# A change to a kernel

A Trainium2 kernel in Tile. Each change is traced through the code before it is run; then its result is given, and at the end why.

## The inputs

From the reference program:

~~~python
D_MODEL = 2048
BATCH = 1
SEQ = 256
DEPTH = 2
HEAD_DIM = 64
N_Q_HEADS = 16
N_KV_HEADS = 4
GQA_GROUP = N_Q_HEADS // N_KV_HEADS
ATTN_WIDTH = N_Q_HEADS * HEAD_DIM
KV_WIDTH = N_KV_HEADS * HEAD_DIM
WINDOW = 128
BLOCK = 128
SSM_WIDTH = D_MODEL // 2
SSM_GROUP_CH = 16
SSM_GROUPS = SSM_WIDTH // SSM_GROUP_CH
SSM_STATE = 64
DT_MIN = 1e-3
DT_MAX = 1e-1
D_FF = -(-8 * D_MODEL // (3 * 256)) * 256
OFF_Q = 0
OFF_K = OFF_Q + ATTN_WIDTH
OFF_V = OFF_K + KV_WIDTH
OFF_U = OFF_V + KV_WIDTH
OFF_G = OFF_U + SSM_WIDTH
IN_WIDTH = OFF_G + 2 * D_MODEL
RMS_EPS = 1e-6
kernel_name = "hybrid_swa_sink_s5_gated_block"
~~~

The reference program's inputs, by name, type and shape:

~~~text
x: float32 [1, 256, 2048]
norm_mix_g: float32 [2, 2048]
w_in: float32 [2, 2048, 6656]
gate_bias: float32 [2, 4096]
q_norm_g: float32 [2, 64]
k_norm_g: float32 [2, 64]
attn_sinks: float32 [2, 16]
ssm_lambda_re: float32 [2, 64, 64]
ssm_lambda_im: float32 [2, 64, 64]
ssm_log_dt: float32 [2, 64]
ssm_b_re: float32 [2, 64, 64, 16]
ssm_b_im: float32 [2, 64, 64, 16]
ssm_c_re: float32 [2, 64, 16, 64]
ssm_c_im: float32 [2, 64, 16, 64]
ssm_d: float32 [2, 1024]
ssm_glu_w: float32 [2, 1024, 1024]
ssm_glu_b: float32 [2, 1024]
w_attn_branch: float32 [2, 1024, 2048]
w_ssm_branch: float32 [2, 1024, 2048]
w_out: float32 [2, 2048, 2048]
norm_ffn_g: float32 [2, 2048]
w_ffn_in: float32 [2, 2048, 11264]
w_ffn_out: float32 [2, 5632, 2048]
~~~

## The kernel

This version passes the check below.

~~~python
import math
from contextlib import ExitStack
import numpy as np
import concourse.bass as bass
import concourse.tile as tile
from concourse import mybir
from concourse.masks import make_identity
F32 = mybir.dt.float32
F32R = mybir.dt.float32r
I32 = mybir.dt.int32
AF = mybir.ActivationFunctionType
ALU = mybir.AluOpType
AX = mybir.AxisListType
PSUM = bass.MemoryType.PSUM
P = 128
T = 256
D = 2048
L = 2
KT = D // P
DFF = 5632
FT = DFF // P
EPS = 1e-6
MASKED = -1e30
MAGIC = 12582912.0
CSLICE = 8
PARAMS = (
    ("norm_mix_g", 32),
    ("lam_re", 64),
    ("lam_im", 64),
    ("log_dt", 64),
    ("norm_ffn_g", 32),
    ("gate_bias", 64),
    ("glu_b", 16),
    ("d_skip", 16),
    ("qk_g", 4),
    ("sinks", 32),
)
FPARTS = (16, 16, 12)
DK = 4
SK = 4
class Weights:
    LOADS, PARTS = 4, 4
    def __init__(self, nc, pool):
        self.nc = nc
        self.pool = pool
        self.pieces = []
        self.raw = {}
        self.ready = {}
        self.n_loaded = 0
        self.n_split = 0
    def add(self, src, k0, k1):
        first = len(self.pieces)
        self.pieces += [src[:, k : min(k + SK, k1), :] for k in range(k0, k1, SK)]
        return range(first, len(self.pieces))
    def load(self, upto):
        while self.n_loaded <= min(upto, len(self.pieces) - 1):
            i = self.n_loaded
            src = self.pieces[i]
            w = self.pool.tile([P, SK, 256], F32, name=f"w32_{i}", tag="w32", bufs=self.LOADS)
            self.nc.sync.dma_start(w[:, : src.shape[1], :], src)
            self.raw[i] = (w, src.shape[1])
            self.n_loaded += 1
    def split(self, upto):
        nc = self.nc
        while self.n_split <= min(upto, len(self.pieces) - 1):
            i = self.n_split
            self.load(i)
            w, m = self.raw.pop(i)
            hi = self.pool.tile([P, SK, 256], F32R, name=f"whi_{i}", tag="whi", bufs=self.PARTS)
            lo = self.pool.tile([P, SK, 256], F32R, name=f"wlo_{i}", tag="wlo", bufs=self.PARTS)
            nc.scalar.copy(hi[:, :m, :], w[:, :m, :])
            nc.vector.tensor_sub(lo[:, :m, :], w[:, :m, :], hi[:, :m, :].bitcast(F32))
            self.ready[i] = (hi, lo, m)
            self.n_split += 1
    def get(self, i):
        self.split(i + self.PARTS - 2)
        self.load(i + self.PARTS - 2 + self.LOADS)
        return self.ready.pop(i)
class Clock:
    def __init__(self):
        self.now = 0
        self.jobs = {}
    def later(self, n, fn, *args):
        self.jobs.setdefault(self.now + max(n, 1), []).append((fn, args))
    def stages(self, n, gen, step=1):
        def go():
            if next(gen, "end") != "end":
                self.later(step, go)
        self.later(n, go)
    def tick(self):
        self.now += 1
        for fn, args in self.jobs.pop(self.now, []):
            fn(*args)
    def flush(self):
        while self.jobs:
            self.tick()
def build(ctx, tc, a, out):
    nc = tc.nc
    v, s, g, pe = nc.vector, nc.scalar, nc.gpsimd, nc.tensor
    ctx.enter_context(tc.manual_schedule())
    cst = ctx.enter_context(tc.tile_pool(name="cst", bufs=1))
    wp = ctx.enter_context(tc.tile_pool(name="wp", bufs=2))
    big = ctx.enter_context(tc.tile_pool(name="big", bufs=1))
    tmp = ctx.enter_context(tc.tile_pool(name="tmp", bufs=1))
    accp = ctx.enter_context(tc.tile_pool(name="accp", bufs=2, space=PSUM))
    auxp = ctx.enter_context(tc.tile_pool(name="auxp", bufs=4, space=PSUM))
    drp = ctx.enter_context(tc.tile_pool(name="drp", bufs=1, space=bass.MemoryType.DRAM))
    uid = [0]
    def nm(x):
        uid[0] += 1
        return f"{x}_{uid[0]}"
    def p8(x, shape, dt=F32):
        return big.tile(shape, dt, name=nm(x), tag="p8", bufs=8)
    def p32(x, shape, dt=F32):
        return big.tile(shape, dt, name=nm(x), tag="p32", bufs=2)
    def t2(x, shape=None, dt=F32):
        return tmp.tile(shape or [P, 2, T], dt, name=nm(x), tag="t2", bufs=7)
    def aux(x, shape=None):
        return auxp.tile(shape or [P, 512], F32, name=nm(x), tag="aux", bufs=4)
    ck = Clock()
    later, stages = ck.later, ck.stages
    W = Weights(nc, wp)
    plan = {}
    w_in, w_glu, w_ab, w_sb, w_o, w_fi, w_fo = (a[n] for n in ("w_in", "w_glu", "w_ab", "w_sb", "w_out", "w_fi", "w_fo"))
    def want(key, src, k0=0, k1=None):
        plan[key] = W.add(src, k0, src.shape[1] if k1 is None else k1)
    for l in range(L):
        for i in (6, 7, 8, 9, 4, 5, 0, 1, 2, 3, *range(10, 18)):
            want((l, "in", i), w_in[l, i])
        for i in range(8):
            want((l, "ab", i), w_ab[l, i])
        for i in range(18, 26):
            want((l, "in", i), w_in[l, i])
        for i in range(4):
            want((l, "glu", i), w_glu[l, i])
        for i in range(8):
            want((l, "sb", i), w_sb[l, i])
        for i in range(8):
            want((l, "o", i), w_o[l, i])
        f0 = 0
        for part, nf in enumerate(FPARTS):
            for i in range(f0 // 2, (f0 + nf) // 2):
                want((l, "fg", i), w_fi[l, i])
                want((l, "fu", i), w_fi[l, 22 + i])
            for i in range(8):
                want((l, "fo", part, i), w_fo[l, i], f0, f0 + nf)
            f0 += nf
    x_dram = a["x"].rearrange("(k p) t -> p k t", p=P)
    xs = [p8("x", [P, 8, T]) for _ in range(2)]
    for i in range(8):
        nc.sync.dma_start(xs[i // 4][:, 2 * (i % 4) : 2 * (i % 4) + 2, :], x_dram[:, 2 * i : 2 * i + 2, :])
        if i % 2 == 0:
            W.load(i // 2)
    ones = cst.tile([P, P], F32, name="ones")
    g.memset(ones, 1.0 / D)
    eps = cst.tile([P, 1], F32, name="eps")
    g.memset(eps, EPS)
    NC = L * 32
    params = cst.tile([P, sum(n for _, n in PARAMS)], F32, name="params")
    s.dma_start(params, a["params"])
    par, c0 = {}, 0
    for name, n in PARAMS:
        par[name] = params[:, c0 : c0 + n]
        c0 += n
    lam_r, lam_i, ldt, sinks = (par[n] for n in ("lam_re", "lam_im", "log_dt", "sinks"))
    g_mix, g_ffn, gate_b, glu_b, d_skip, qkg = (
        par[n].rearrange("p (l k) -> p l k", l=L) for n in ("norm_mix_g", "norm_ffn_g", "gate_bias", "glu_b", "d_skip", "qk_g")
    )
    ident = cst.tile([P, P], F32, name="ident")
    make_identity(nc, ident)
    blk = cst.tile([P, P], F32, name="blk")
    g.memset(blk, 0.0)
    g.memset(blk[0:64, 0:64], 1.0 / 64)
    g.memset(blk[64:128, 64:128], 1.0 / 64)
    ndist = cst.tile([P, 3, P], F32, name="ndist")
    for k, base in ((0, 0), (1, -P), (2, 0)):
        nd = ndist[:, k, :]
        g.iota(nd, pattern=[[1, P]], base=base, channel_multiplier=-1, allow_small_or_imprecise_dtypes=True)
        if base == 0:
            g.affine_select(out=nd, in_=nd, compare_op=ALU.is_ge, fill=MASKED, base=0, pattern=[[-1, P]], channel_multiplier=1)
        else:
            g.affine_select(out=nd, in_=nd, compare_op=ALU.is_gt, fill=MASKED, base=0, pattern=[[1, P]], channel_multiplier=-1)
    def slab(key, rhs, wide):
        ps = accp.tile([P, 2, 512], F32, name=nm("acc"), tag="acc", bufs=2)
        pieces = plan[key]
        k = 0
        for i in pieces:
            hi, lo, m = W.get(i)
            for j in range(m):
                x = rhs(k)
                end = i == pieces[-1] and j == m - 1
                for t in range(2):
                    wh, wl = (w[:, j, t * P : t * P + P] for w in (hi, lo))
                    if wide:
                        mm = [(ps[:, t, :], wh, x.rearrange("p a t -> p (a t)")), (ps[:, t, T:], wl, x[:, 0, :])]
                        if k > 0:
                            mm.reverse()
                    else:
                        mm = [(ps[:, t, :T], wh, x[:, 0, :]), (ps[:, t, :T], wh, x[:, 1, :]), (ps[:, t, :T], wl, x[:, 0, :])]
                    for n, (o, w, r) in enumerate(mm):
                        pe.matmul(o, w, r, start=k == 0 and n == 0, stop=end and n == len(mm) - 1, skip_group_check=True)
                k += 1
            ck.tick()
        return ps
    def joined(ps, x="j"):
        t = t2(x)
        v.tensor_reduce(t, ps.rearrange("p s (a t) -> p s t a", a=2), axis=AX.X, op=ALU.add)
        return t
    def over(r):
        return r.unsqueeze(1).to_broadcast([P, 2, T])
    def split(hi, lo, src):
        s.copy(hi, src)
        v.tensor_sub(lo, src, hi.bitcast(F32))
    table = [None]
    def tables(name):
        if table[0] != name:
            s.preload_act_table_set(name)
            table[0] = name
    def sigmoid(o, i, **kw):
        tables("sigmoid_and_others")
        s.activation(o, i, AF.Sigmoid, **kw)
    def rsqrt(y, ps, shape):
        tables("natural_log_exp_and_others")
        y0 = t2("rs0", shape)
        s.activation(y0, ps, AF.Ln, bias=eps[:, 0:1])
        s.activation(y0, y0, AF.Exp, scale=-0.5)
        e = t2("rs1", shape)
        v.scalar_tensor_tensor(e, ps, EPS, y0, ALU.add, ALU.mult)
        v.scalar_tensor_tensor(e, e, -0.5, y0, ALU.mult, ALU.mult)
        v.scalar_tensor_tensor(y, e, 1.5, y0, ALU.add, ALU.mult)
    class Norm:
        def __init__(self, gain, first=False):
            self.gain = gain
            self.first = first
            self.h = p32("h", [P, KT, 2, T], F32R)
            self.acc = tmp.tile([P, 2, T], F32, name=nm("ssq"), tag="ssq", bufs=1)
            self.r = tmp.tile([P, T], F32, name=nm("rms"), tag="rms", bufs=2)
        def feed(self, i, x):
            for r in range(2):
                k = 2 * i + r
                gk = self.gain[:, k : k + 1]
                hi, lo = self.h[:, k, 0, :], self.h[:, k, 1, :]
                s.activation(hi, x[:, r, :], AF.Copy, scale=gk)
                v.scalar_tensor_tensor(lo, x[:, r, :], gk, hi.bitcast(F32), ALU.mult, ALU.subtract)
            q = self.acc if i == 0 else t2("sq")
            e = g if self.first else v
            s.activation(q, x, AF.Square)
            if i > 0:
                e.tensor_add(self.acc, self.acc, q)
        def finish(self):
            ps = aux("ms")[:, :T]
            for r in range(2):
                pe.matmul(ps, ones, self.acc[:, r, :], start=r == 0, stop=r == 1)
            rsqrt(self.r, ps, [P, T])
        def rhs(self, k):
            return self.h[:, k, :, :]
    norm = Norm(g_mix[:, 0], first=True)
    W.split(0)
    for i in range(8):
        norm.feed(i, xs[i // 4][:, 2 * (i % 4) : 2 * (i % 4) + 2, :])
        if i % 4 == 1:
            W.split(i // 4 + 1)
    pmask = cst.tile([P, 2], F32, name="pmask")
    def vexp(dst, x, w):
        n, r, q = w
        v.tensor_scalar(dst, x, -103.9, 88.7, ALU.max, ALU.min)
        yield
        v.tensor_scalar(n, dst, math.log2(math.e), MAGIC, ALU.mult, ALU.add)
        yield
        v.tensor_scalar_sub(n, n, MAGIC)
        yield
        v.scalar_tensor_tensor(r, n, -0.693359375, dst, ALU.mult, ALU.add)
        yield
        v.scalar_tensor_tensor(r, n, 2.12194440e-4, r, ALU.mult, ALU.add)
        yield
        v.tensor_scalar_mul(q, r, 1.9875691500e-4)
        yield
        for c in (1.3981999507e-3, 8.3334519073e-3, 4.1665795894e-2, 1.6666665459e-1, 5.0000001201e-1):
            v.scalar_tensor_tensor(q, q, c, r, ALU.add, ALU.mult)
            yield
        v.scalar_tensor_tensor(q, q, 1.0, r, ALU.add, ALU.mult)
        yield
        v.tensor_scalar_add(dst, q, 1.0)
        yield
        half = r
        v.tensor_scalar(half, n, 0.5, MAGIC, ALU.mult, ALU.add)
        yield
        v.tensor_scalar_sub(half, half, MAGIC)
        yield
        v.tensor_sub(n, n, half)
        yield
        for m in (half, n):
            v.tensor_scalar(m, m, 127.0, 8388608.0, ALU.add, ALU.mult)
            yield
            v.tensor_copy(q.bitcast(I32), m)
            yield
            v.tensor_mul(dst, dst, q)
            yield
    def vsincos(sn, cs, x, w):
        n, r, z, q, m = w
        v.tensor_scalar(n, x, 2.0 / math.pi, MAGIC, ALU.mult, ALU.add)
        yield
        v.tensor_scalar_sub(n, n, MAGIC)
        yield
        v.scalar_tensor_tensor(r, n, -1.5703125, x, ALU.mult, ALU.add)
        yield
        v.scalar_tensor_tensor(r, n, -4.837512969970703125e-4, r, ALU.mult, ALU.add)
        yield
        v.scalar_tensor_tensor(r, n, -7.54978995489188216e-8, r, ALU.mult, ALU.add)
        yield
        v.tensor_mul(z, r, r)
        yield
        v.tensor_scalar_mul(q, z, -1.9515295891e-4)
        yield
        v.scalar_tensor_tensor(q, q, 8.3321608736e-3, z, ALU.add, ALU.mult)
        yield
        v.scalar_tensor_tensor(q, q, -1.6666654611e-1, z, ALU.add, ALU.mult)
        yield
        v.tensor_mul(q, q, r)
        yield
        v.tensor_add(sn, q, r)
        yield
        v.tensor_scalar_mul(q, z, 2.443315711809948e-5)
        yield
        v.scalar_tensor_tensor(q, q, -1.388731625493765e-3, z, ALU.add, ALU.mult)
        yield
        v.scalar_tensor_tensor(q, q, 4.166664568298827e-2, z, ALU.add, ALU.mult)
        yield
        v.scalar_tensor_tensor(q, q, -0.5, z, ALU.add, ALU.mult)
        yield
        v.tensor_scalar_add(cs, q, 1.0)
        yield
        h, b = r, z
        v.tensor_scalar(h, n, 0.5, -0.25, ALU.mult, ALU.add)
        yield
        v.tensor_scalar_add(h, h, MAGIC)
        yield
        v.tensor_scalar_sub(h, h, MAGIC)
        yield
        v.scalar_tensor_tensor(m, h, -2.0, n, ALU.mult, ALU.add)
        yield
        v.tensor_scalar(b, h, 0.5, -0.25, ALU.mult, ALU.add)
        yield
        v.tensor_scalar_add(b, b, MAGIC)
        yield
        v.tensor_scalar_sub(b, b, MAGIC)
        yield
        v.scalar_tensor_tensor(b, b, -2.0, h, ALU.mult, ALU.add)
        yield
        v.tensor_scalar(b, b, -2.0, 1.0, ALU.mult, ALU.add)
        yield
        om = n
        v.tensor_scalar(om, m, -1.0, 1.0, ALU.mult, ALU.add)
        yield
        v.tensor_mul(h, sn, om)
        yield
        v.tensor_mul(q, cs, m)
        yield
        v.tensor_mul(sn, sn, m)
        yield
        v.tensor_mul(cs, cs, om)
        yield
        v.tensor_sub(cs, cs, sn)
        yield
        v.tensor_add(sn, h, q)
        yield
        v.tensor_mul(cs, cs, b)
        yield
        v.tensor_mul(sn, sn, b)
        yield
    qg = cst.tile([P, L], F32, name="qg")
    a_r, a_i, f_r, f_i, n_ai = (cst.tile([P, NC], F32, name=x) for x in ("a_r", "a_i", "f_r", "f_i", "n_ai"))
    scan_c = cst.tile([P, L, 2, 2, 32], F32, name="scan_c")
    def coefficients():
        v.tensor_reduce(pmask, ident.rearrange("p (q g h) -> p g q h", g=2, h=16), axis=AX.XY, op=ALU.add)
        v.tensor_scalar_mul(qg, qkg[:, :, 0], 0.125)
        ww = p8("cw", [P, 11, NC])
        w = [ww[:, i, :] for i in range(8)]
        dt, mag, th = (ww[:, i, :] for i in range(8, 11))
        yield from vexp(dt, ldt, w[:3])
        v.tensor_mul(mag, lam_r, dt)
        v.tensor_mul(th, lam_i, dt)
        chains = [vexp(mag, mag, w[:3]), vsincos(a_i, a_r, th, w[3:8])]
        while chains:
            chains = [c for c in chains if next(c, "end") != "end"]
            yield
        den, p, q, ar1, p2, q2 = w[:6]
        v.tensor_mul(a_r, a_r, mag)
        v.tensor_mul(a_i, a_i, mag)
        v.tensor_mul(den, lam_r, lam_r)
        v.tensor_scalar_sub(ar1, a_r, 1.0)
        v.tensor_mul(p2, lam_i, lam_i)
        yield
        v.tensor_mul(p, ar1, lam_r)
        v.tensor_mul(q, a_i, lam_i)
        v.tensor_add(den, den, p2)
        v.tensor_mul(p2, a_i, lam_r)
        v.tensor_mul(q2, ar1, lam_i)
        yield
        v.tensor_add(f_r, p, q)
        v.reciprocal(p, den)
        v.tensor_sub(f_i, p2, q2)
        yield
        v.tensor_mul(f_r, f_r, p)
        v.tensor_mul(f_i, f_i, p)
        v.tensor_mul(p, a_r, a_r)
        v.tensor_mul(q, a_i, a_i)
        v.tensor_mul(q2, a_r, a_i)
        yield
        v.tensor_sub(p, p, q)
        v.tensor_scalar_mul(n_ai, a_i, -1.0)
        v.tensor_scalar_mul(q2, q2, 2.0)
        for l in range(L):
            f = slice(32 * l, 32 * l + 32)
            yield
            v.tensor_copy(scan_c[:, l, 0, 0, :], p[:, f])
            v.tensor_copy(scan_c[:, l, 1, 1, :], p[:, f])
            v.tensor_copy(scan_c[:, l, 1, 0, :], q2[:, f])
            v.tensor_scalar_mul(scan_c[:, l, 0, 1, :], q2[:, f], -1.0)
    def sliced(gen, n):
        for i, _ in enumerate(gen):
            if i % n == n - 1:
                yield
    def per_pair(c, l):
        return c[:, 32 * l : 32 * l + 32].unsqueeze(2).to_broadcast([P, 32, 16])
    HALF = (slice(0, 64), slice(64, 128))
    def cplx(e, dst_r, dst_i, c, x, w):
        e.tensor_mul(w[0], c[0], x[0])
        e.tensor_mul(w[1], c[1], x[1])
        for h in range(2):
            e.tensor_sub(dst_r(h), w[0][HALF[h]], w[1][HALF[h]])
        e.tensor_mul(w[0], c[0], x[1])
        e.tensor_mul(w[1], c[1], x[0])
        for h in range(2):
            e.tensor_add(dst_i(h), w[0][HALF[h]], w[1][HALF[h]])
    ssm = {}
    def prepare(l, e, pause):
        bw = p32("pw", [P, 8192])
        en = [bw[:, 2048 * i : 2048 * i + 2048].rearrange("p (q r m c) -> p q r m c", q=16, r=2, m=2) for i in range(2)]
        sm = [bw[:, 4096 + 512 * i : 4608 + 512 * i].rearrange("p (q c) -> p q c", q=32) for i in range(8)]
        b_c, w, bb, cc = sm[0:2], sm[2:4], sm[4:6], sm[6:8]
        for t, n in zip(b_c + cc, ("b_re", "b_im", "c_re", "c_im")):
            g.dma_start(t, a[n][:, l])
        for x in en:
            g.memset(x, 0.0)
        yield
        def place(x, m, h):
            return x[HALF[h], :, :, m, 16 * h : 16 * h + 16].rearrange("p q r c -> p (q r) c")
        f, ab = ((per_pair(f_r, l), per_pair(f_i, l)), (per_pair(a_r, l), per_pair(a_i, l)))
        cplx(e, lambda h: bb[0][HALF[h]], lambda h: bb[1][HALF[h]], f, b_c, w)
        yield
        for ri in range(2):
            for h in range(2):
                s.copy(place(en[ri], 1, h), bb[ri][HALF[h]])
        cplx(e, lambda h: place(en[0], 0, h), lambda h: place(en[1], 0, h), ab, bb, w)
        e.tensor_scalar_mul(cc[1], cc[1], -1.0)
        for _ in range(pause):
            yield
        bt = [p8("bt", [P, 16, P]) for _ in range(2)]
        for ri in range(2):
            for q in range(4):
                ps = aux("bt")
                for i in range(4):
                    pe.transpose(ps[:, P * i : P * i + P], en[ri][:, 4 * q + i].rearrange("p r m c -> p (r m c)"), ident)
                s.copy(bt[ri][:, 4 * q : 4 * q + 4, :].rearrange("p q c -> p (q c)"), ps)
                if q % 2:
                    yield
        k0 = cst.tile([P, 8, P], F32, name=nm("k0"), tag="k0")
        g.memset(k0, 0.0)
        ps = aux("k0")
        for pr in range(32):
            o = 32 * (pr % 4)
            for ri in range(2):
                pe.matmul(
                    ps[o : o + 32, 16 * (pr // 4) : 16 * (pr // 4) + 16],
                    en[ri][:, pr // 2, pr % 2, 1, :],
                    cc[ri][:, pr, :],
                    start=ri == 0,
                    stop=ri == 1,
                    skip_group_check=True,
                )
        yield
        for j in range(4):
            f = slice(32 * j, 32 * j + 32)
            v.tensor_mul(
                k0[f, :, f].rearrange("p k (g c) -> p k g c", g=2),
                ps[f, :P].rearrange("p (k c) -> p k c", k=8).unsqueeze(2).to_broadcast([32, 8, 2, 16]),
                pmask[f].unsqueeze(1).unsqueeze(3).to_broadcast([32, 8, 2, 16]),
            )
        ssm[l] = (bt, k0)
    x_scr = drp.tile([D, T], F32, name="x_scr")
    x_scr_v = x_scr.rearrange("(k p) t -> p k t", p=P)
    out_v = out.rearrange("(k p) t -> p k t", p=P)
    def layer(l, norm):
        last_layer = l == L - 1
        rms = norm.r
        t0 = ck.now
        def at(n, fn, *args):
            later(t0 + n - ck.now, fn, *args)
        u = p8("u", [P, 8, 2, P])
        ur = p8("ur", [P, 16, P])
        def evict_u(i, ps):
            v.tensor_mul(
                u[:, 2 * i : 2 * i + 2, :, :].rearrange("p s m c -> p s c m"),
                ps[:, :, :T].rearrange("p s (c m) -> p s c m", m=2),
                over(rms).rearrange("p s (c m) -> p s c m", m=2),
            )
            for j in range(4):
                for m in range(2):
                    o = 64 * (j % 2) + 32 * m
                    dst, src = ur[o : o + 32, 4 * i + j // 2 : 4 * i + 4 : 2, :], u[32 * j : 32 * j + 32, 2 * i : 2 * i + 2, m, :]
                    if m:
                        v.tensor_copy(dst, src)
                    else:
                        s.copy(dst, src)
        hold = {}
        def states_in(n):
            if n == 0:
                hold["S"] = p32("S", [P, P, 2, 32])
            S, bt = hold["S"], ssm[l][0]
            q4, r = n // 2, n % 2
            ps = aux("v")
            o = 64 * r
            for i in range(2):
                for ri in range(2):
                    c0 = P * (2 * i + ri)
                    pe.matmul(ps[:, c0 : c0 + P], bt[ri][o : o + 64, 2 * q4 + i, :], ur[o : o + 64, 2 * q4 + i, :], start=True, stop=True)
            s.copy(
                S[:, :, :, 4 * q4 + r : 4 * q4 + r + 3 : 2].rearrange("p c r q -> p q r c"),
                ps.rearrange("p (q r c) -> p q r c", q=2, r=2),
            )
        at(2 if l else 6, norm.finish)
        for i in range(4):
            ps = slab((l, "in", 6 + i), norm.rhs, False)
            later(1 if i else 3, evict_u, i, ps)
        v0 = 20 if l else 27
        for n in range(16):
            at(v0 + n // 2, states_in, n)
        def scan(first, last):
            S = hold["S"]
            for c in range(first, last):
                pr = tmp.tile([P, 2, 2, 32], F32, name=nm("sc"), tag="sc", bufs=2)
                v.tensor_mul(pr, scan_c[:, l], S[:, c - 1].unsqueeze(1).to_broadcast([P, 2, 2, 32]))
                v.tensor_add(S[:, c], S[:, c], pr[:, :, 0, :])
                v.tensor_add(S[:, c], S[:, c], pr[:, :, 1, :])
        s0, s1 = v0 + 10, 108
        for n in range(s0, s1):
            c = [1 + (P - 1) * (m - s0) // (s1 - s0) for m in (n, n + 1)]
            at(n, scan, *c)
        q = p8("q", [P, 8, T])
        kv = p8("kv", [P, 8, T])
        kt, vt, vs = kv[:, 0:2, :], kv[:, 2:4, :], kv[:, 4:6, :]
        def normed(z, ps, gain):
            v.tensor_mul(z, ps[:, :, :T], over(rms))
            sq = t2("qsq")
            s.activation(sq, z, AF.Square)
            yield
            yield
            pq = aux("qn")
            pe.matmul(pq, blk, sq.rearrange("p a t -> p (a t)"), start=True, stop=True)
            rs = t2("qrs")
            rsqrt(rs, pq.rearrange("p (a t) -> p a t", a=2), [P, 2, T])
            v.scalar_tensor_tensor(z, z, gain, rs, ALU.mult, ALU.mult)
        def values(ps):
            v.tensor_mul(vt, ps[:, :, :T], over(rms))
            yield
            yield
            pt = aux("vt")
            for n in range(2):
                for j in range(2):
                    pe.transpose(pt[:, 256 * n + P * j : 256 * n + P * j + P], vt[:, j, P * n : P * n + P], ident)
            s.copy(vs, pt.rearrange("p (n c) -> p n c", n=2))
        ps = slab((l, "in", 4), norm.rhs, False)
        stages(1, normed(kt, ps, qkg[:, l, 1:2]))
        ps = slab((l, "in", 5), norm.rhs, False)
        stages(1, values(ps))
        for i in range(4):
            ps = slab((l, "in", i), norm.rhs, False)
            stages(1, normed(q[:, 2 * i : 2 * i + 2, :], ps, qg[:, l : l + 1]))
        ya = [p8("ya", [P, 4, 2, T], F32R) for _ in range(2)]
        def attend(j):
            aa, ii = j // 4, j % 4
            scs, pss = [], []
            sm = tmp.tile([P, 8, 2, 2], F32, name=nm("sm"), tag="sm", bufs=2)
            mx, nmx, es, den, rd = (sm[:, i] for i in range(5))
            sk = sinks[:, 16 * l + 2 * j : 16 * l + 2 * j + 2]
            for b in range(2):
                o = 64 * b
                ps = aux("sc")
                pss.append(ps)
                pe.matmul(ps[:, 0:P], q[o : o + 64, j, 0:P], kt[o : o + 64, aa, 0:P], start=True, stop=True)
                pe.matmul(ps[:, P : 3 * P], q[o : o + 64, j, P : 2 * P], kt[o : o + 64, aa, :], start=True, stop=True)
                sc = t2("scs", [P, 3, P])
                scs.append(sc)
                head = 8 * aa + 4 * b + ii
                s.activation(sc, ndist, AF.Copy, scale=2.0 ** (-8.0 * (head + 1) / 16))
            for b in range(2):
                pv = pss[b][:, : 3 * P].rearrange("p (k s) -> p k s", k=3)
                for n in range(2):
                    f = slice(n, 2 * n + 1)
                    v.tensor_tensor_reduce(scs[b][:, f, :], scs[b][:, f, :], pv[:, f, :], 1.0, sk[:, b : b + 1], ALU.add, ALU.max, accum_out=mx[:, b, n : n + 1])
            v.tensor_scalar_mul(nmx, mx, -1.0)
            v.tensor_add(es, sk.unsqueeze(2).to_broadcast([P, 2, 2]), nmx)
            yield
            for b in range(2):
                for n in range(2):
                    z = scs[b][:, n : 2 * n + 1, :]
                    s.activation(z, z, AF.Exp, bias=nmx[:, b, n : n + 1], accum_out=den[:, b, n : n + 1])
            s.activation(es, es, AF.Exp)
            v.tensor_add(den, den, es)
            v.reciprocal(rd, den)
            for b in range(2):
                for n in range(2):
                    z = scs[b][:, n : 2 * n + 1, :]
                    v.tensor_scalar_mul(z, z, rd[:, b, n : n + 1])
            yield
            yield
            pts = []
            for b in range(2):
                pt = aux("pt")
                for k in range(3):
                    pe.transpose(pt[:, P * k : P * k + P], scs[b][:, k, :], ident)
                x = t2("pts", [P, 3, P])
                s.copy(x.rearrange("p k c -> p (k c)"), pt[:, : 3 * P])
                pts.append(x)
            yield
            yp = aux("y")
            for b in range(2):
                o = 64 * b
                vv = slice(P * aa + o, P * aa + o + 64)
                pe.matmul(yp[o : o + 64, 0:P], vs[:, 0, vv], pts[b][:, 0, :], start=True, stop=True)
                for k in range(2):
                    pe.matmul(yp[o : o + 64, P : 2 * P], vs[:, k, vv], pts[b][:, 1 + k, :], start=k == 0, stop=k == 1)
            split(ya[j // 4][:, j % 4, 0, :], ya[j // 4][:, j % 4, 1, :], yp[:, :T])
        for j in range(8):
            stages(1 + 4 * j - (j == 7), attend(j))
        ga = []
        def evict_ga(i, ps):
            v.tensor_mul(ga[i // 4][:, 2 * (i % 4) : 2 * (i % 4) + 2, :], ps[:, :, :T], over(rms))
        for i in range(8):
            if i % 4 == 0:
                ga.append(p8("ga", [P, 8, T]))
            ps = slab((l, "in", 10 + i), norm.rhs, False)
            later(1, evict_ga, i, ps)
        def sigmoids():
            for i in range(16):
                t = ga[i // 8][:, i % 8, :]
                sigmoid(t, t, bias=gate_b[:, l, i : i + 1])
                if i % 4 == 3:
                    yield
        stages(2, sigmoids())
        def evict_ab(i, ps):
            t = ga[i // 4][:, 2 * (i % 4) : 2 * (i % 4) + 2, :]
            v.tensor_mul(t, t, ps[:, :, :T])
        for i in range(8):
            ps = slab((l, "ab", i), lambda k: ya[k // 4][:, k % 4, :, :], False)
            later(1, evict_ab, i, ps)
        def c_matrices():
            cw = p8("cc", [P, 4, 32, 16])
            cc = [cw[:, i] for i in range(4)]
            for t, n in zip(cc, ("c_re", "c_im")):
                g.dma_start(t, a[n][:, l])
            cb, ca = (p8("cb", [P, 2, 32, 32]) for _ in range(2))
            hold["c"] = (cb, ca)
            g.memset(cb, 0.0)
            g.memset(ca, 0.0)
            yield
            def place(x, ri, h):
                return x[HALF[h], ri, :, 16 * h : 16 * h + 16]
            v.tensor_scalar_mul(cc[1], cc[1], -1.0)
            for ri in range(2):
                for h in range(2):
                    s.copy(place(cb, ri, h), cc[ri][HALF[h]])
            yield
            cplx(v, lambda h: place(ca, 0, h), lambda h: place(ca, 1, h), (per_pair(a_r, l), per_pair(n_ai, l)), cc[0:2], cc[2:4])
        stages(3, c_matrices())
        gs = []
        def evict_gs(i, ps):
            t = t2("gs")
            v.tensor_mul(t, ps[:, :, :T], over(rms))
            for r in range(2):
                sigmoid(gs[i // 4][:, 2 * (i % 4) + r, :], t[:, r, :], bias=gate_b[:, l, 16 + 2 * i + r : 17 + 2 * i + r])
        def channels(k):
            if k == 0:
                hold["y"] = p8("y", [P, 8, T])
                hold["yg"] = None
            y, S, (cb, ca), k0 = hold["y"], hold["S"], hold["c"], ssm[l][1]
            ps = aux("ys")
            pe.matmul(ps[:, 0:P], k0[:, k, :], u[:, k, 0, :], start=True, stop=False, skip_group_check=True)
            for ri in range(2):
                for i in range(4):
                    o, pr = 32 * i, 4 * k + i
                    pe.matmul(ps[o : o + 32, 1:P], ca[:, ri, pr, :], S[:, 0 : P - 1, ri, pr], start=False, stop=ri == 1, skip_group_check=True)
            for i in range(4):
                o, pr = 32 * i, 4 * k + i
                for ri in range(2):
                    pe.matmul(ps[o : o + 32, P : 2 * P], cb[:, ri, pr, :], S[:, :, ri, pr], start=ri == 0, stop=ri == 1, skip_group_check=True)
            v.scalar_tensor_tensor(
                y[:, k, :].rearrange("p (c m) -> p m c", m=2),
                u[:, k, :, :],
                d_skip[:, l, k : k + 1],
                ps[:, :T].rearrange("p (m c) -> p m c", m=2),
                ALU.mult,
                ALU.add,
            )
        def gelu(k):
            if k == 0:
                hold["yg"] = p32("yg", [P, 2, 8, 2, T], F32R)
            yg = hold["yg"]
            yy = hold["y"][:, 2 * k : 2 * k + 2, :]
            e = t2("gl")
            s.activation(e, yy, AF.Square)
            v.tensor_scalar(e, e, 0.044715, 1.0, ALU.mult, ALU.add)
            v.tensor_mul(e, e, yy)
            s.activation(e, e, AF.Tanh, scale=math.sqrt(2.0 / math.pi))
            yield
            v.tensor_scalar(e, e, 1.0, 0.5, ALU.add, ALU.mult)
            v.tensor_mul(yy, yy, e)
            split(yg[:, 0, 2 * k : 2 * k + 2, 0, :], yg[:, 0, 2 * k : 2 * k + 2, 1, :], yy)
        for k in range(8):
            at(s1 + k // 2, channels, k)
        for k in range(4):
            stages(t0 + s1 + 5 + k - ck.now, gelu(k))
        for i in range(8):
            if i % 4 == 0:
                gs.append(p8("gs", [P, 8, T]))
            ps = slab((l, "in", 18 + i), norm.rhs, False)
            later(1, evict_gs, i, ps)
        yg, y = hold["yg"], hold["y"]
        def evict_glu(i, ps):
            t = t2("glu")
            for r in range(2):
                sigmoid(t[:, r, :], ps[:, r, :T], bias=glu_b[:, l, 2 * i + r : 2 * i + r + 1])
            v.tensor_mul(t, t, y[:, 2 * i : 2 * i + 2, :])
            split(yg[:, 1, 2 * i : 2 * i + 2, 0, :], yg[:, 1, 2 * i : 2 * i + 2, 1, :], t)
        for i in range(4):
            ps = slab((l, "glu", i), lambda k: yg[:, 0, k, :, :], False)
            evict_glu(i, ps)
        mg = p32("mg", [P, KT, 2, T], F32R)
        def evict_sb(i, ps):
            t = t2("sb")
            f = slice(2 * (i % 4), 2 * (i % 4) + 2)
            v.tensor_mul(t, ps[:, :, :T], gs[i // 4][:, f, :])
            v.tensor_add(t, t, ga[i // 4][:, f, :])
            split(mg[:, 2 * i : 2 * i + 2, 0, :], mg[:, 2 * i : 2 * i + 2, 1, :], t)
        for i in range(8):
            ps = slab((l, "sb", i), lambda k: yg[:, 1, k, :, :], False)
            if i < 7:
                later(1, evict_sb, i, ps)
            else:
                evict_sb(i, ps)
        norm2 = Norm(g_ffn[:, l])
        xn = [p8("xn", [P, 8, T]) for _ in range(2)]
        src = x_dram if l == 0 else x_scr_v
        def x_tile(i):
            return xn[i // 4][:, 2 * (i % 4) : 2 * (i % 4) + 2, :]
        for i in range(8):
            xo = t2("xo")
            g.dma_start(xo, src[:, 2 * i : 2 * i + 2, :])
            ps = slab((l, "o", i), lambda k: mg[:, k, :, :], True)
            t = x_tile(i)
            v.tensor_add(t, xo, ps[:, :, :T])
            v.tensor_add(t, t, ps[:, :, T:])
            norm2.feed(i, t)
        later(2, norm2.finish)
        nxt = None
        if not last_layer:
            stages(30, prepare(l + 1, v, 2), 3)
        def gate(ps, i):
            t = joined(ps)
            v.tensor_mul(t, t, over(norm2.r))
            sg = t2("sg")
            sigmoid(sg, t)
            hold["g", i] = (t, sg)
            yield
            v.tensor_mul(t, t, sg)
            v.tensor_mul(t, t, over(norm2.r))
        def up(ps, i, hh):
            t, sg = hold.pop(("g", i))
            x = joined(ps)
            v.tensor_mul(x, x, t)
            split(hh[:, :, 0, :], hh[:, :, 1, :], x)
        f0 = 0
        for part, nf in enumerate(FPARTS):
            hid = [p8("hid", [P, 4, 2, T], F32R) for _ in range(nf // 4)]
            for i in range(nf // 2):
                ps = slab((l, "fg", f0 // 2 + i), norm2.rhs, True)
                stages(3 if part == 0 and i == 0 else 1, gate(ps, i))
                ps = slab((l, "fu", f0 // 2 + i), norm2.rhs, True)
                hh = hid[i // 2][:, 2 * (i % 2) : 2 * (i % 2) + 2]
                if i < nf // 2 - 1:
                    later(1, up, ps, i, hh)
                else:
                    up(ps, i, hh)
            last = part == len(FPARTS) - 1
            for i in range(8):
                ps = slab((l, "fo", part, i), lambda k: hid[k // 4][:, k % 4, :, :], True)
                t = x_tile(i)
                v.tensor_add(t, t, ps[:, :, :T])
                v.tensor_add(t, t, ps[:, :, T:])
                if last:
                    if last_layer:
                        nc.sync.dma_start(out_v[:, 2 * i : 2 * i + 2, :], t)
                    else:
                        g.dma_start(x_scr_v[:, 2 * i : 2 * i + 2, :], t)
                        if nxt is None:
                            nxt = Norm(g_mix[:, l + 1])
                        nxt.feed(i, t)
            f0 += nf
        return nxt
    stages(1, sliced(coefficients(), CSLICE))
    first = prepare(0, g, 7)
    later(1, next, first)
    stages(12, first)
    for l in range(L):
        norm = layer(l, norm)
    ck.flush()
def _layout(inputs):
    A = {k: np.asarray(w) for k, w in inputs.items()}
    def slabs(w):
        l, k, n = w.shape
        return w.reshape(l, k // P, P, n // 256, 256).transpose(0, 3, 2, 1, 4)
    def features(w):
        l, n = w.shape
        return w.reshape(l, n // P, P).transpose(2, 0, 1)
    w_in = A["w_in"]
    wq = w_in[:, :, :1024].reshape(L, D, 2, 2, 4, 64).transpose(0, 1, 2, 4, 3, 5).reshape(L, D, 1024)
    w_ab = A["w_attn_branch"].reshape(L, 2, 2, 4, 64, D).transpose(0, 1, 3, 2, 4, 5).reshape(L, 1024, D)
    p = {
        "norm_mix_g": features(A["norm_mix_g"]),
        "norm_ffn_g": features(A["norm_ffn_g"]),
        "lam_re": A["ssm_lambda_re"].reshape(L, 32, 2, 64).transpose(2, 3, 0, 1),
        "lam_im": A["ssm_lambda_im"].reshape(L, 32, 2, 64).transpose(2, 3, 0, 1),
        "log_dt": A["ssm_log_dt"].reshape(L, 32, 2).transpose(2, 0, 1)[:, None].repeat(64, axis=1),
        "gate_bias": features(A["gate_bias"]),
        "glu_b": features(A["ssm_glu_b"]),
        "d_skip": features(A["ssm_d"]),
        "qk_g": np.tile(np.stack([A["q_norm_g"].T, A["k_norm_g"].T], axis=2), (2, 1, 1)),
        "sinks": A["attn_sinks"].reshape(1, L, 2, 2, 4).transpose(0, 1, 2, 4, 3).repeat(P, axis=0),
    }
    r = {
        "x": A["x"][0].T,
        "params": np.concatenate([p[n].reshape(P, -1) for n, _ in PARAMS], axis=1),
        "b_re": A["ssm_b_re"].reshape(L, 32, 2, 64, 16).transpose(2, 3, 0, 1, 4).reshape(P, L, 32, 16),
        "b_im": A["ssm_b_im"].reshape(L, 32, 2, 64, 16).transpose(2, 3, 0, 1, 4).reshape(P, L, 32, 16),
        "c_re": A["ssm_c_re"].reshape(L, 32, 2, 16, 64).transpose(2, 4, 0, 1, 3).reshape(P, L, 32, 16),
        "c_im": A["ssm_c_im"].reshape(L, 32, 2, 16, 64).transpose(2, 4, 0, 1, 3).reshape(P, L, 32, 16),
        "w_in": slabs(np.concatenate([wq, w_in[:, :, 1024:]], axis=2)),
        "w_glu": slabs(A["ssm_glu_w"]),
        "w_ab": slabs(w_ab),
        "w_sb": slabs(A["w_ssm_branch"]),
        "w_out": slabs(A["w_out"]),
        "w_fi": slabs(A["w_ffn_in"]),
        "w_fo": slabs(A["w_ffn_out"]),
    }
    return {k: np.ascontiguousarray(w) for k, w in r.items()}
def kernel(**inputs):
    import concourse.bacc as bacc
    from concourse.bass_utils import run_bass_kernel_spmd
    arrays = _layout(inputs)
    nc = bacc.Bacc("TRN2", target_bir_lowering=False, num_devices=1)
    aps = {k: nc.dram_tensor(f"in_{k}", w.shape, F32, kind="ExternalInput").ap() for k, w in arrays.items()}
    out = nc.dram_tensor("out_x", (D, T), F32, kind="ExternalOutput").ap()
    with tile.TileContext(nc) as tc, ExitStack() as ctx:
        build(ctx, tc, aps, out)
    got = run_bass_kernel_spmd(nc, [{f"in_{k}": w for k, w in arrays.items()}], core_ids=[0])
    x = got.results[0]["out_x"]
    return np.ascontiguousarray(x.T)[None]
~~~

## The check

Each version is built for the chip and then run in the instruction-level simulator with its race detector on. The run must end, and the outputs must be finite and agree with the reference within bounds. A version can fail by a data race, a semaphore race, a deadlock, NaN or inf, wrong values, a read of memory that it has not written, or a refusal by the build. The simulator fills memory that was never written with NaN and refuses most reads of bytes that still belong to an earlier tile. Tile gives a tile its slot at its first write; tiles of one tag take their slots in the order in which the code first writes them, while other ready work may be reordered; a deadlock over slots is found when the kernel is built. The race detector takes semaphore waits and drains, with what follows from them, as order. Queue order serves between TensorE's matmuls and transposes, except in the row-tile case below; on another engine it does not order a compute instruction's write after an earlier compute instruction's read, whatever the distance. It also counts as data races, when nothing orders them, two engines on one PSUM bank and 32-partition quadrant, reads included; two matmuls from different row tiles of one tiling mode into one bank and quadrant; and two Pool instructions in which different Q7 cores both read or both write the same 16 partitions, the cores being counted from each operand's start partition. A wait on an engine's compute instruction covers its earlier compute instructions. Most reads of SBUF or PSUM bytes last written under another tensor's name are refused, padding included.

## Change 1, to the kernel above

~~~diff
--- before.py
+++ after.py
@@ -47,7 +47,8 @@
         self.raw = {}
         self.ready = {}
         self.n_loaded = 0
-        self.n_split = 0
+        self.n_high = 0
+        self.n_low = 0
     def add(self, src, k0, k1):
         first = len(self.pieces)
         self.pieces += [src[:, k : min(k + SK, k1), :] for k in range(k0, k1, SK)]
@@ -60,21 +61,28 @@
             self.nc.sync.dma_start(w[:, : src.shape[1], :], src)
             self.raw[i] = (w, src.shape[1])
             self.n_loaded += 1
-    def split(self, upto):
-        nc = self.nc
-        while self.n_split <= min(upto, len(self.pieces) - 1):
-            i = self.n_split
+    def high(self, upto):
+        while self.n_high <= min(upto, len(self.pieces) - 1):
+            i = self.n_high
             self.load(i)
-            w, m = self.raw.pop(i)
+            w, m = self.raw[i]
             hi = self.pool.tile([P, SK, 256], F32R, name=f"whi_{i}", tag="whi", bufs=self.PARTS)
+            self.nc.scalar.copy(hi[:, :m, :], w[:, :m, :])
+            self.raw[i] = (w, m, hi)
+            self.n_high += 1
+    def low(self, upto):
+        self.high(upto)
+        while self.n_low <= min(upto, len(self.pieces) - 1):
+            i = self.n_low
+            w, m, hi = self.raw.pop(i)
             lo = self.pool.tile([P, SK, 256], F32R, name=f"wlo_{i}", tag="wlo", bufs=self.PARTS)
-            nc.scalar.copy(hi[:, :m, :], w[:, :m, :])
-            nc.vector.tensor_sub(lo[:, :m, :], w[:, :m, :], hi[:, :m, :].bitcast(F32))
+            self.nc.vector.tensor_sub(lo[:, :m, :], w[:, :m, :], hi[:, :m, :].bitcast(F32))
             self.ready[i] = (hi, lo, m)
-            self.n_split += 1
+            self.n_low += 1
     def get(self, i):
-        self.split(i + self.PARTS - 2)
-        self.load(i + self.PARTS - 2 + self.LOADS)
+        self.high(i + 3)
+        self.low(i + 2)
+        self.load(i + 2 + self.LOADS)
         return self.ready.pop(i)
 class Clock:
     def __init__(self):
@@ -86,7 +94,10 @@
         def go():
             if next(gen, "end") != "end":
                 self.later(step, go)
-        self.later(n, go)
+        if n > 0:
+            self.later(n, go)
+        else:
+            go()
     def tick(self):
         self.now += 1
         for fn, args in self.jobs.pop(self.now, []):
@@ -210,7 +221,7 @@
         return r.unsqueeze(1).to_broadcast([P, 2, T])
     def split(hi, lo, src):
         s.copy(hi, src)
-        v.tensor_sub(lo, src, hi.bitcast(F32))
+        later(1, v.tensor_sub, lo, src, hi.bitcast(F32))
     table = [None]
     def tables(name):
         if table[0] != name:
@@ -224,6 +235,7 @@
         y0 = t2("rs0", shape)
         s.activation(y0, ps, AF.Ln, bias=eps[:, 0:1])
         s.activation(y0, y0, AF.Exp, scale=-0.5)
+        yield
         e = t2("rs1", shape)
         v.scalar_tensor_tensor(e, ps, EPS, y0, ALU.add, ALU.mult)
         v.scalar_tensor_tensor(e, e, -0.5, y0, ALU.mult, ALU.mult)
@@ -236,30 +248,34 @@
             self.acc = tmp.tile([P, 2, T], F32, name=nm("ssq"), tag="ssq", bufs=1)
             self.r = tmp.tile([P, T], F32, name=nm("rms"), tag="rms", bufs=2)
         def feed(self, i, x):
-            for r in range(2):
-                k = 2 * i + r
-                gk = self.gain[:, k : k + 1]
-                hi, lo = self.h[:, k, 0, :], self.h[:, k, 1, :]
-                s.activation(hi, x[:, r, :], AF.Copy, scale=gk)
-                v.scalar_tensor_tensor(lo, x[:, r, :], gk, hi.bitcast(F32), ALU.mult, ALU.subtract)
+            ks = (2 * i, 2 * i + 1)
+            for r, k in enumerate(ks):
+                s.activation(self.h[:, k, 0, :], x[:, r, :], AF.Copy, scale=self.gain[:, k : k + 1])
             q = self.acc if i == 0 else t2("sq")
-            e = g if self.first else v
             s.activation(q, x, AF.Square)
-            if i > 0:
-                e.tensor_add(self.acc, self.acc, q)
+            def rest():
+                for r, k in enumerate(ks):
+                    hi, lo = self.h[:, k, 0, :], self.h[:, k, 1, :]
+                    v.scalar_tensor_tensor(lo, x[:, r, :], self.gain[:, k : k + 1], hi.bitcast(F32), ALU.mult, ALU.subtract)
+                if i > 0:
+                    (g if self.first else v).tensor_add(self.acc, self.acc, q)
+            if self.first:
+                rest()
+            else:
+                later(1, rest)
         def finish(self):
             ps = aux("ms")[:, :T]
             for r in range(2):
                 pe.matmul(ps, ones, self.acc[:, r, :], start=r == 0, stop=r == 1)
-            rsqrt(self.r, ps, [P, T])
+            yield from rsqrt(self.r, ps, [P, T])
         def rhs(self, k):
             return self.h[:, k, :, :]
     norm = Norm(g_mix[:, 0], first=True)
-    W.split(0)
+    W.low(0)
     for i in range(8):
         norm.feed(i, xs[i // 4][:, 2 * (i % 4) : 2 * (i % 4) + 2, :])
         if i % 4 == 1:
-            W.split(i // 4 + 1)
+            W.low(i // 4 + 1)
     pmask = cst.tile([P, 2], F32, name="pmask")
     def vexp(dst, x, w):
         n, r, q = w
@@ -427,10 +443,13 @@
     def cplx(e, dst_r, dst_i, c, x, w):
         e.tensor_mul(w[0], c[0], x[0])
         e.tensor_mul(w[1], c[1], x[1])
+        yield
         for h in range(2):
             e.tensor_sub(dst_r(h), w[0][HALF[h]], w[1][HALF[h]])
+        yield
         e.tensor_mul(w[0], c[0], x[1])
         e.tensor_mul(w[1], c[1], x[0])
+        yield
         for h in range(2):
             e.tensor_add(dst_i(h), w[0][HALF[h]], w[1][HALF[h]])
     ssm = {}
@@ -447,12 +466,13 @@
         def place(x, m, h):
             return x[HALF[h], :, :, m, 16 * h : 16 * h + 16].rearrange("p q r c -> p (q r) c")
         f, ab = ((per_pair(f_r, l), per_pair(f_i, l)), (per_pair(a_r, l), per_pair(a_i, l)))
-        cplx(e, lambda h: bb[0][HALF[h]], lambda h: bb[1][HALF[h]], f, b_c, w)
+        yield from cplx(e, lambda h: bb[0][HALF[h]], lambda h: bb[1][HALF[h]], f, b_c, w)
         yield
         for ri in range(2):
             for h in range(2):
                 s.copy(place(en[ri], 1, h), bb[ri][HALF[h]])
-        cplx(e, lambda h: place(en[0], 0, h), lambda h: place(en[1], 0, h), ab, bb, w)
+        yield
+        yield from cplx(e, lambda h: place(en[0], 0, h), lambda h: place(en[1], 0, h), ab, bb, w)
         e.tensor_scalar_mul(cc[1], cc[1], -1.0)
         for _ in range(pause):
             yield
@@ -529,21 +549,24 @@
                 S[:, :, :, 4 * q4 + r : 4 * q4 + r + 3 : 2].rearrange("p c r q -> p q r c"),
                 ps.rearrange("p (q r c) -> p q r c", q=2, r=2),
             )
-        at(2 if l else 6, norm.finish)
+        at(2 if l else 5, stages, 0, norm.finish())
         for i in range(4):
             ps = slab((l, "in", 6 + i), norm.rhs, False)
             later(1 if i else 3, evict_u, i, ps)
-        v0 = 20 if l else 27
+        v0 = 20 if l else 29
         for n in range(16):
             at(v0 + n // 2, states_in, n)
         def scan(first, last):
             S = hold["S"]
             for c in range(first, last):
-                pr = tmp.tile([P, 2, 2, 32], F32, name=nm("sc"), tag="sc", bufs=2)
-                v.tensor_mul(pr, scan_c[:, l], S[:, c - 1].unsqueeze(1).to_broadcast([P, 2, 2, 32]))
-                v.tensor_add(S[:, c], S[:, c], pr[:, :, 0, :])
-                v.tensor_add(S[:, c], S[:, c], pr[:, :, 1, :])
-        s0, s1 = v0 + 10, 108
+                prs = [tmp.tile([P, 2, 2, 16], F32, name=nm("sc"), tag="sc", bufs=4) for _ in range(2)]
+                fs = (slice(0, 16), slice(16, 32))
+                for pr, f in zip(prs, fs):
+                    v.tensor_mul(pr, scan_c[:, l, :, :, f], S[:, c - 1, :, f].unsqueeze(1).to_broadcast([P, 2, 2, 16]))
+                for r in range(2):
+                    for pr, f in zip(prs, fs):
+                        v.tensor_add(S[:, c, :, f], S[:, c, :, f], pr[:, :, r, :])
+        s0, s1 = v0 + 9, 109
         for n in range(s0, s1):
             c = [1 + (P - 1) * (m - s0) // (s1 - s0) for m in (n, n + 1)]
             at(n, scan, *c)
@@ -552,14 +575,14 @@
         kt, vt, vs = kv[:, 0:2, :], kv[:, 2:4, :], kv[:, 4:6, :]
         def normed(z, ps, gain):
             v.tensor_mul(z, ps[:, :, :T], over(rms))
+            yield
             sq = t2("qsq")
             s.activation(sq, z, AF.Square)
-            yield
             yield
             pq = aux("qn")
             pe.matmul(pq, blk, sq.rearrange("p a t -> p (a t)"), start=True, stop=True)
             rs = t2("qrs")
-            rsqrt(rs, pq.rearrange("p (a t) -> p a t", a=2), [P, 2, T])
+            yield from rsqrt(rs, pq.rearrange("p (a t) -> p a t", a=2), [P, 2, T])
             v.scalar_tensor_tensor(z, z, gain, rs, ALU.mult, ALU.mult)
         def values(ps):
             v.tensor_mul(vt, ps[:, :, :T], over(rms))
@@ -672,7 +695,7 @@
                 for h in range(2):
                     s.copy(place(cb, ri, h), cc[ri][HALF[h]])
             yield
-            cplx(v, lambda h: place(ca, 0, h), lambda h: place(ca, 1, h), (per_pair(a_r, l), per_pair(n_ai, l)), cc[0:2], cc[2:4])
+            yield from cplx(v, lambda h: place(ca, 0, h), lambda h: place(ca, 1, h), (per_pair(a_r, l), per_pair(n_ai, l)), cc[0:2], cc[2:4])
         stages(3, c_matrices())
         gs = []
         def evict_gs(i, ps):
@@ -710,8 +733,10 @@
             yy = hold["y"][:, 2 * k : 2 * k + 2, :]
             e = t2("gl")
             s.activation(e, yy, AF.Square)
+            yield
             v.tensor_scalar(e, e, 0.044715, 1.0, ALU.mult, ALU.add)
             v.tensor_mul(e, e, yy)
+            tables("sigmoid_and_others")
             s.activation(e, e, AF.Tanh, scale=math.sqrt(2.0 / math.pi))
             yield
             v.tensor_scalar(e, e, 1.0, 0.5, ALU.add, ALU.mult)
@@ -720,7 +745,7 @@
         for k in range(8):
             at(s1 + k // 2, channels, k)
         for k in range(4):
-            stages(t0 + s1 + 5 + k - ck.now, gelu(k))
+            stages(t0 + s1 + 2 + k - ck.now, gelu(k))
         for i in range(8):
             if i % 4 == 0:
                 gs.append(p8("gs", [P, 8, T]))
@@ -731,11 +756,13 @@
             t = t2("glu")
             for r in range(2):
                 sigmoid(t[:, r, :], ps[:, r, :T], bias=glu_b[:, l, 2 * i + r : 2 * i + r + 1])
+            if i < 3:
+                yield
             v.tensor_mul(t, t, y[:, 2 * i : 2 * i + 2, :])
             split(yg[:, 1, 2 * i : 2 * i + 2, 0, :], yg[:, 1, 2 * i : 2 * i + 2, 1, :], t)
         for i in range(4):
             ps = slab((l, "glu", i), lambda k: yg[:, 0, k, :, :], False)
-            evict_glu(i, ps)
+            stages(0, evict_glu(i, ps))
         mg = p32("mg", [P, KT, 2, T], F32R)
         def evict_sb(i, ps):
             t = t2("sb")
@@ -762,10 +789,10 @@
             v.tensor_add(t, xo, ps[:, :, :T])
             v.tensor_add(t, t, ps[:, :, T:])
             norm2.feed(i, t)
-        later(2, norm2.finish)
+        stages(2, norm2.finish())
         nxt = None
         if not last_layer:
-            stages(30, prepare(l + 1, v, 2), 3)
+            stages(30, prepare(l + 1, v, 2), 2)
         def gate(ps, i):
             t = joined(ps)
             v.tensor_mul(t, t, over(norm2.r))
@@ -809,7 +836,7 @@
             f0 += nf
         return nxt
     stages(1, sliced(coefficients(), CSLICE))
-    first = prepare(0, g, 7)
+    first = prepare(0, g, 2)
     later(1, next, first)
     stages(12, first)
     for l in range(L):
~~~

### Trace

**Step 1. Inventory.**
- `Weights`: `split` becomes `high` (ScalarE copy, tag `whi`) and `low` (VectorE subtract, tag `wlo`). `get` calls `high(i + 3)`, `low(i + 2)`, `load(i + 6)`.
- `Clock.stages`: n = 0 runs at once.
- `split(hi, lo, src)`: the subtract comes one tick later.
- `rsqrt` becomes a generator. `y0` (t2) and its PSUM source live across a tick.
- `Norm.feed`: low half and `acc` add deferred, except for `first`. `finish` becomes a generator.
- `cplx` becomes a generator with three yields. `prepare` gains yields; pause is 7→2 and step 3→2.
- Layer: finish at 5, `v0` 29, scan in two halves (`sc` [P,2,2,16], bufs 4), `s0 = v0 + 9`, `s1` 109.
- `normed` moves its yields. `gelu` starts at `s1 + 2 + k`, gains a yield and a table preload. `evict_glu` becomes a generator.

**Step 2. Are all new generators driven?** `rsqrt` has two callers, both `yield from`. `cplx` has three, all `yield from`. `finish` goes through `at(..., stages, 0, norm.finish())` and `stages(2, norm2.finish())`. `evict_glu` goes through `stages(0, ...)`; with i = 3 it ends on the first `next`. None is left unrun.

**Step 3. Weight slots.** Startup loads 0..3, and `low(0)`, `low(1)`, `low(2)` consume 0..2. `get(0)`: `high(3)` makes hi 0..3, four tiles for four slots; lo 0..2; `load(6)` leaves w32 3..6, four of four. In a middle trip, `get(i)` writes hi i+3 into the slot of hi i-1, whose matmuls are already emitted. `low(i + 2)` frees w32 i+2 before `load(i + 6)`. At the end each loop is capped by `len(self.pieces) - 1`. The pair in `raw` becomes a triple in `high` before `low` pops it. There is no cycle.

**Step 4. Tick map.** `ck.tick()` runs once per piece. Relative to t0: in 6..9 end at 16, in 4,5 at 24, q at 40, ga at 72, ab at 88, gs at 120, glu at 128, sb at 144, o at 176.

**Step 5. Can a matmul be emitted before the deferred low half it reads?**
- `ya`: `attend(7)` starts at 40+28 = 68, with steps 69, 70, 71, 72; copy at 72, subtract at 73. The ab slab starts after 72. Its piece 0 reads k = 0..3, tick 73 runs, and piece 1 reads k = 7. The order holds by one tick.
- `yg[:, 0]`: gelu(3) runs 114, 115, 116, subtract at 117; glu starts at 120.
- `yg[:, 1]`: i = 2 has its sigmoid at 126, copy at 127, subtract at 128. i = 3 copies at 128 and subtracts at 129. sb piece 1 (k = 4..7) comes after 129.
- `mg`: i = 7 copies at 144 and subtracts at 145; k = 14, 15 are read in piece 3, after 147.
- `hid`: part 0's last low half comes one tick into `fo`, and k = 14, 15 sit in piece 3. In part 2, k = 10, 11 sit in piece 2.
- `norm.h`: the last `rest` runs one tick into the next slab; its k = 14, 15 belong to piece 3.

**Step 6. Sum of squares and rms.** `rest` runs at +1 and both later `finish` calls run at +2, so the last add precedes the `ones` matmul. Layer 0 finishes at 5 and writes `r` at 6; `evict_u(0)` is at 4+3 = 7. Layer 1 writes `r` at 3. norm2 writes it at 179, and the first gate is at 180+3 = 183.

**Step 7. Are deferred sources overwritten first?** `yp`, glu's `t`, `x` in `up` and the sb tile are not rewritten. `yy` is only read by glu afterwards. `xn` is next rewritten by `fo`, long after norm2's `rest`. The next norm's last `rest` reads `t` at layer 1's tick 1, while `u` takes a p8 slot only at 7.

**Step 8. prepare(0).** Coefficients take roughly 65 to 75 yields, eight per tick, so they end around tick 9 or 10; `f_r` is needed at 12, as before. From 12: cplx 12..15, copies 16, cplx 17..20, transposes 22..25, k0 matmuls 26, `ssm[0]` at 27. `states_in` begins at 29, so the key exists. `S` may take the `pw` slot, last read at 26. `ur` is complete at 17. States end at 36, before the scan at 38; in layer 1, states run 20..27 and the scan starts at 29.

**Step 9. Scan arithmetic.** `pr[a, b] = scan_c[a, b] * S[c-1][b]`, halved on the last axis; then r = 0 and r = 1 are added to S[c]. The old sum order is kept. Four `sc` tiles of 256 bytes equal two of 512. Chunks run from c = 1 to 127, the last at 108; channels start at 109.

**Step 10. The p32 pair near gelu.** Does `yg` get a slot while `h` is read until 120? Channels 6, 7 read `S` at 112; gelu(0) steps at 111, 112, 113, and first writes `yg` at 113. S is therefore released by work already emitted. This margin was wider, but it closes. `mg` follows `h`, and norm2's `h` follows `yg`. `pw` at 206 follows `mg`, and ends after 16 yields times 2, at 238, well before the next `h`.

**Step 11. The p8 count.** At 109: u, ga two, cb, ca, gs two, y make eight of eight; `cc` is last read at 96. At 30: u, ur, bt two, kv, q make six. During FFN part 0: xn two, hid four, bt two make eight.

**Step 12. t2 and aux counts.** At 44: two `scs`, `rs0`, `rs1`, `qrs` are five, then `pts` follow the last three. At 68: `scs` of j = 6 and 7 and two `pts` are six of seven. gelu holds three plus one gs tile. A gate pair holds `t`, `sg`, `x`. For aux, at 45 attend(1) takes two and `yp` a third, held until 46; `qn` lives two ticks beside `states_in` tiles used one at a time; the k0 tile at 27 coexists with `vt`. The count stays within four. An acc tile is still read within the next slab.

**Step 13. Attention inputs and tables.** `normed` now ends at +4: kt at 24, q0 at 32, q3 at 44. attend(0) reads at 41 and attend(6) at 65. The last Ln/Exp preload precedes the Exp at 42; sigmoids begin at 74. Tanh sits in `sigmoid_and_others`, as the Trainium skill's ScalarE page lists.

**Step 14. cplx order.** The `w` buffers belong to one call, no second user comes between the yields, and Pool receives its instructions in the old sequence. Cross-engine hazards are ordinary tile dependencies.

**Step 15. Weighing.** No fault was found. The riskiest new access is the low half of `ya` k = 7, written at tick 73 and closed by the `ck.tick()` between ab's pieces 0 and 1; next is the `yg` slot at 113 against `S` at 112. The forecast is that the version passes.

Verdict before the run: it passes the check (chance of passing: 90 in 100).

### Result

The version passed the check.

## Why change 1 passed

A near version read memory that it had not written, or went out of bounds:

~~~text
RuntimeError: Attempt to read data for sbuf tensor rms_5_125 (id: 20) accessed memory that's uninitialized
~~~

From that version to this one:

~~~diff
--- before.py
+++ after.py
@@ -550,5 +550,5 @@
                 ps.rearrange("p (q r c) -> p q r c", q=2, r=2),
             )
-        at(2 if l else 6, stages, 0, norm.finish())
+        at(2 if l else 5, stages, 0, norm.finish())
         for i in range(4):
             ps = slab((l, "in", 6 + i), norm.rhs, False)
~~~

The place that the near version tests is the first read of layer 0's `rms`. `rsqrt` now has a `yield` after `Exp`, so `finish` takes two ticks and writes `self.r` on the second. The first slab has four pieces and ends at tick 4, and `later(1 if i else 3, evict_u, i, ps)` puts `evict_u(0)` at tick 7. With `at(2 if l else 5, stages, 0, norm.finish())` the generator starts at 5, and `stages` with n = 0 runs it at once. Its second part writes `r` at 6, one tick before the read.

In the near version the start is 6, so the second part falls on 7. `tick` runs jobs in the order in which they were registered: `evict_u` was registered at tick 4, the continuation only at 6. The multiply by `over(rms)` is therefore emitted before any write of the tile. Tile derives dependencies from code order, so that read has no producer, and the simulator reports `rms_5_125` as uninitialized. The two versions differ in this one number.

Before change 1, start 6 was safe because `finish` wrote `r` in a single tick, ahead of 7. The deciding rule, emission order within the clock, comes from the code; the message confirms the unwritten read.

On a chip. No chip run of this version is shown, and a pass in the simulator leaves that open.

The trace in hindsight. The forecast was right. Step 6 decided it: finish at 5, `r` at 6, `evict_u(0)` at 7. The near run shows that this one-tick margin is real; step 15 passed over it for `ya` and the `yg` slot.

Step 8 is false: "roughly 65 to 75 yields, eight per tick, so they end around tick 9 or 10". The yields are 22 for the first `vexp`, 35 for the chains loop and 6 after it, 63 in all, so the last part runs at tick 8, still before 12.

The pass settles, for the simulator, the slot doubts of steps 10 to 12.

To carry over. When a one-step helper on a tick clock becomes a generator, recompute the tick of its final write against its first reader, and on a tie compare which job was registered first.
